# A change to a kernel

A Trainium2 kernel in Tile. Each change is traced through the code before it is run; then its result is given, and at the end why.

## The inputs

From the reference program:

~~~python
D_MODEL = 1024
BATCH = 1
SEQ = 256
DEPTH = 2
N_EVEN = (DEPTH + 1) // 2
N_ODD = DEPTH // 2
D_FF = 2816
N_MOD = 9
EPS = 1e-6
ATT_HEADS = 4
ATT_QK_DIM = 64
ATT_V_DIM = 2 * ATT_QK_DIM
QK_COLS = ATT_HEADS * 2 * ATT_QK_DIM
ATT_WIDTH = ATT_HEADS * ATT_V_DIM
Q_BLOCK = 128
POOL_WINDOWS = (2, 4, 8, 16)
POOL_GROUPS = len(POOL_WINDOWS)
POOL_WIDTH = D_MODEL // 2
POOL_GROUP_DIM = POOL_WIDTH // POOL_GROUPS
AB_IN_WIDTH = 2 * QK_COLS + ATT_WIDTH + POOL_WIDTH
MIX_WIDTH = ATT_WIDTH + POOL_WIDTH
CONV_WIDTH = D_MODEL
CONV_K = 3
kernel_name = "hybrid_diffattn_pool_shortconv_macaron_adaln"
_drawn_inputs = setup_inputs
def setup_inputs(seed: int = 0) -> dict:
    key = jax.random.key(seed)
    ks = jax.random.split(key, 24)
    f32 = jnp.float32
    def nrm(k, shape, scale):
        return jax.random.normal(k, shape, f32) * scale
    D = D_MODEL
    return {
        "x": nrm(ks[0], (BATCH, SEQ, D), 1.0),
        "c": nrm(ks[1], (BATCH, D), 1.0),
        "norm_g": 1.0 + nrm(ks[2], (DEPTH, 3, D), 0.05),
        "w_ada": nrm(ks[3], (DEPTH, D, N_MOD * D), D ** -0.5),
        "b_ada": nrm(ks[4], (DEPTH, N_MOD * D), 0.02),
        "ffn_wg": nrm(ks[5], (DEPTH, 2, D, D_FF), D ** -0.5),
        "ffn_wu": nrm(ks[6], (DEPTH, 2, D, D_FF), D ** -0.5),
        "ffn_wd": nrm(ks[7], (DEPTH, 2, D_FF, D), D_FF ** -0.5),
        "w_in_ab": nrm(ks[8], (N_EVEN, D, AB_IN_WIDTH), D ** -0.5),
        "qk_norm_g": 1.0 + nrm(ks[9], (N_EVEN, 2, ATT_QK_DIM), 0.05),
        "lambda_q1": nrm(ks[10], (N_EVEN, ATT_QK_DIM), 0.1),
        "lambda_k1": nrm(ks[11], (N_EVEN, ATT_QK_DIM), 0.1),
        "lambda_q2": nrm(ks[12], (N_EVEN, ATT_QK_DIM), 0.1),
        "lambda_k2": nrm(ks[13], (N_EVEN, ATT_QK_DIM), 0.1),
        "subln_g": 1.0 + nrm(ks[14], (N_EVEN, ATT_V_DIM), 0.05),
        "pool_w": nrm(ks[15], (N_EVEN, POOL_GROUPS, POOL_GROUP_DIM, POOL_GROUP_DIM), POOL_GROUP_DIM ** -0.5),
        "pool_scale": 1.0 + nrm(ks[16], (N_EVEN, POOL_WIDTH), 0.1),
        "w_out_ab": nrm(ks[17], (N_EVEN, MIX_WIDTH, D), MIX_WIDTH ** -0.5),
        "w_in_c": nrm(ks[18], (N_ODD, D, 3 * CONV_WIDTH), D ** -0.5),
        "conv_w": nrm(ks[19], (N_ODD, CONV_K, CONV_WIDTH), CONV_K ** -0.5),
        "w_out_c": nrm(ks[20], (N_ODD, CONV_WIDTH, D), CONV_WIDTH ** -0.5),
    }
def setup_inputs(seed=0):
    import zlib
    import numpy as np
    out = dict(_drawn_inputs(seed))
    spreads = {}
    factors = {'qk_norm_g': 4.14, 'lambda_q1': 8.0, 'lambda_q2': 3.016, 'subln_g': 2.844}
    for name, (base, spread) in spreads.items():
        noise = np.random.default_rng([zlib.crc32(name.encode()), seed]).standard_normal(out[name].shape)
        drawn = base * np.exp(spread * noise) if base else spread * noise
        out[name] = __import__('jax').numpy.asarray(drawn.astype(out[name].dtype))
    for name, factor in factors.items():
        out[name] = (out[name] * factor).astype(out[name].dtype)
    return out
~~~

## The kernel

This version passes the check below. Parts that the changes do not touch are left out, as marked.

~~~python
import math
from contextlib import ExitStack
import concourse.bass as bass
import concourse.tile as tile
from concourse import mybir
from concourse.masks import make_identity
from concourse._compat import with_exitstack
F32 = mybir.dt.float32
F32R = mybir.dt.float32r
BF16 = mybir.dt.bfloat16
I32 = mybir.dt.int32
AF = mybir.ActivationFunctionType
ALU = mybir.AluOpType
AX = mybir.AxisListType
PSUM = bass.MemoryType.PSUM
ENG = mybir.EngineType
P = 128
D = 1024
T = 256
TX = T + 2
KT = D // P
# ... lines 22 to 30 left out
UBUF = 5
HBUF = 6
POOL_EVERY = 4
RAW_UNITS = 7
WARM = 3
NEG = -1.0e30
ADAB, RAWB = 4, 4
RATE, LATENCY = 0.36e6, 2.0
COST, COST_MM, BURST = 0.6, 0.109, 1.5
LANDED = 8.0
ODELAY = (3, 1)
DTICK = 1.0
# ... lines 43 to 48 stand in the diff
        self.pe, self.raw, self.post, self.lo, self.ticks, self.enter = pe, raw, post, lo, ticks, enter
        self.cost = (COST if raw is None else 24 * COST_MM) if cost is None else cost * COST_MM
        self.away, self.keep, self.hold, self.w = None, keep, 0.0, None
@with_exitstack
def trunk(ctx: ExitStack, tc: tile.TileContext, x, c, norm_g, w_ada, b_ada, ffn_wg, ffn_wu, ffn_wd,
          w_in_ab, qk_norm_g, lambda_q1, lambda_k1, lambda_q2, lambda_k2, subln_g, pool_w,
          pool_scale, w_out_ab, w_in_c, conv_w, w_out_c, out):
    nc = tc.nc
    const = ctx.enter_context(tc.tile_pool(name="const", bufs=1))
    rawp = ctx.enter_context(tc.tile_pool(name="rawp", bufs=RAWB))
    unitp = ctx.enter_context(tc.tile_pool(name="unitp", bufs=UBUF))
    hp = ctx.enter_context(tc.tile_pool(name="hp", bufs=1))
    scr = ctx.enter_context(tc.tile_pool(name="scr", bufs=2))
    adap = ctx.enter_context(tc.tile_pool(name="adap", bufs=ADAB))
    ps_u = ctx.enter_context(tc.tile_pool(name="ps_u", bufs=3, space=PSUM))
    ps_m = ctx.enter_context(tc.tile_pool(name="ps_m", bufs=1, space=PSUM))
    ps_a = ctx.enter_context(tc.tile_pool(name="ps_a", bufs=4, space=PSUM))
    ctx.enter_context(tc.manual_schedule(engines={ENG.PE, ENG.DVE, ENG.Activation, ENG.Pool, ENG.SP}))
    count = [0]
    def nm(s):
        count[0] += 1
        return f"{s}_{count[0]}"
    def banks2(tag):
        return [bank(ps_a, "acc") for _ in range(2)]
    def bank(pool, tag):
        if tag == "misc":
            pay()
        return pool.tile([P, 512], F32, name=nm(tag), tag=tag)
    stack = [None]
    def phase(name):
        if stack[0] is not None:
            stack[0].__exit__(None, None, None)
        stack[0] = tc.tile_pool(name=nm(name), bufs=1, reuse_waits="tile")
        return stack[0].__enter__()
    owed, background = [], []
    def pay():
        while owed:
            owed.pop()()
    c_sb = const.tile([P, KT], F32, name="c_sb")
    nc.sync.dma_start(out=c_sb, in_=c[0].rearrange("(p k) -> p k", k=KT))
    cact = const.tile([P, KT], F32, name="cact")
    nc.scalar.activation(out=cact, in_=c_sb, func=AF.Silu)
    ident = const.tile([P, P], F32, name="ident")
    make_identity(nc, ident)
    fold = const.tile([P, 64], F32, name="fold")
    nc.vector.tensor_tensor(out=fold, in0=ident[:, 0:64], in1=ident[:, 64:P], op=ALU.add)
    ones = const.tile([P, P], F32, name="ones")
    nc.gpsimd.memset(ones, 1.0)
    params = const.tile([P, 2 * P], F32, name="params")
    nb = NMOD * KT
    NOFF = nb
    BOFF = (0, P)
    COFF, PSOFF, SBOFF, QOFF = P + nb, P + nb + 24, P + nb + 28, P + nb + 29
# ... lines 102 to 107 left out
    def ada_reduce(pt, raw, h, n=P):
        nc.vector.tensor_reduce(out=raw[:, 4 * h:4 * h + 4], in_=pt[:, 0:4 * n].rearrange("p (t k) -> p t k", t=4),
                                axis=AX.X, op=ALU.add)
    def ada_turn(acc, pt, m=None):
        m = ident if m is None else m
        n = m.shape[1]
        for t in range(4):
            nc.tensor.matmul(pt[:, t * n:(t + 1) * n], lhsT=acc[:, t * P:(t + 1) * P], rhs=m, start=True, stop=True,
                             is_transpose=n == P, skip_group_check=True)
    def ada_done(layer, i, raw):
        m = const.tile([P, KT], F32, name=nm("mod"))
        b0 = BOFF[layer] + i * KT
        nc.vector.tensor_tensor(out=m, in0=raw, in1=params[:, b0:b0 + KT], op=ALU.add)
        mods[(layer, i)] = m
    def ada_mac(acc, w, k):
        if k == 0:
            nc.vector.tensor_scalar(out=acc, in0=w, scalar1=cact[:, 0:1], scalar2=None, op0=ALU.mult)
        else:
# ... lines 126 to 149 stand in the diff
        landed[0] = max(landed[0], clock[0]) + words * P * 4 / RATE
        return landed[0] + LATENCY
    def fetch():
        while pieces and len(fetched) < ADAB:
            layer, i, k = pieces.pop(0)
# ... lines 155 to 173 stand in the diff
        pay()
    need = [0]
    def schedule(upto, rate):
        def go():
            need[0] = upto
            pace[:] = rate
        return go
    def scale_vec(layer, j):
        v = const.tile([P, KT], F32, name=nm("gsc"))
        g0 = NOFF + (layer * 3 + j) * KT
        nc.vector.scalar_tensor_tensor(out=v, in0=mods[(layer, 3 * j + 1)], scalar=1.0,
# ... lines 185 to 192 left out
    def load_raw(src, nk, ncol):
        t = rawp.tile([P, SLOT], F32, name=nm("raw"), tag="raw")
# ... lines 195 to 197 left out
    class Load:
        def __init__(self, src, nk, ncol):
            self.args, self.v = (src, nk, ncol), None
        def get(self):
            if self.v is None:
# ... lines 203 to 212 left out
    def mm(ps, w, xs, start, stop, ks=None):
        wh, wl = w
        ks = range(len(xs)) if ks is None else ks
# ... lines 216 to 223 left out
    def split_act(pool, src, tag):
        hi = pool.tile([P, T], F32R, name=nm("ah"), tag=f"{tag}h")
        lo = pool.tile([P, T], F32R, name=nm("al"), tag=f"{tag}l")
        nc.scalar.copy(hi, src)
        def low():
            nc.vector.tensor_tensor(out=lo, in0=src, in1=hi.bitcast(F32), op=ALU.subtract)
        return (hi, lo), low
    steps, splits, lead_loads = [], [], []
    done = [0, 0, 0]
    def add(step):
        steps.append(step)
        return step
# ... lines 236 to 241 left out
    def home(s):
        if s.away is not None and HBUF:
            return s.away["pool"], "dw", HBUF
        return unitp, "w", UBUF
    def split_high(until):
        while done[0] < len(splits) and splits[done[0]].at + splits[done[0]].hold <= until:
            s = splits[done[0]]
            pool, tag, bufs = home(s)
            if live.get(tag, 0) >= bufs:
                break
            live[tag] = live.get(tag, 0) + 1
            r = s.raw()
            size = math.prod(r.shape[1:])
            hi = pool.tile([P, 1024 if s.away is None else size], F32R, name=nm("wh"), tag=tag + "h", bufs=bufs)
            nc.scalar.copy(shaped(hi, r), r)
            s.w = (r, hi)
            done[0] += 1
    def split_low(until, pool_until):
        while done[1] < done[0]:
            s = splits[done[1]]
            pool = (done[1] + 1) % POOL_EVERY == 0 if s.lo is None else s.lo == "pool"
            if s.at + s.hold > (pool_until if pool else until):
                break
            r, hi = s.w
            mem, tag, bufs = home(s)
            size = math.prod(r.shape[1:])
            lo = mem.tile([P, 1024 if s.away is None else size], F32R, name=nm("wl"), tag=tag + "l", bufs=bufs)
            done[1] += 1
            eng = nc.gpsimd if pool else nc.vector
            eng.tensor_tensor(out=shaped(lo, r), in0=r, in1=shaped(hi, r).bitcast(F32), op=ALU.subtract)
            s.w = [v[:, 0:size].rearrange("p (a b) -> p a b", a=r.shape[1]) for v in (hi, lo)]
    def plan():
        t = 0.0
        for s in steps:
            s.at = t
            t += s.cost
            if s.raw is not None:
                splits.append(s)
    def run():
        later, order, left, freed = {}, [], {}, {}
        for s in steps:
            if s.raw is not None:
                if s.raw.load not in left:
                    order.append(s.raw.load)
                    left[s.raw.load] = 0
                left[s.raw.load] += 1
        ahead = [0, 0]
        def loads():
            for d in splits[ahead[1]:done[1]]:
                left[d.raw.load] -= 1
            ahead[1] = done[1]
            while ahead[0] < len(order) and (ahead[0] < RAWB or left[order[ahead[0] - RAWB]] == 0):
                order[ahead[0]].get()
                ahead[0] += 1
        for i, s in enumerate(steps):
            clock[0] = s.at
            if s.enter is not None:
                s.enter()
            pay()
            split_high(s.at + LEAD[0])
            split_low(s.at + LEAD[1], s.at + LEAD[2])
            loads()
            for f in later.pop(i, ()):
                f()
            s.pe(s.w) if s.raw is not None else s.pe()
            if s.raw is not None:
                freed.setdefault(i + s.keep, []).append(home(s)[1])
            s.w = None
            for tag in freed.pop(i, ()):
# ... lines 311 to 318 stand in the diff
    def rsqrt(v, w, pool):
        s = scr.tile([P, 16], I32, name=nm("rs_s"), tag="rs_t")[:, 0:w]
        y = scr.tile([P, 16], F32, name=nm("rs_y"), tag="rs_y")[:, 0:w]
        t = scr.tile([P, 16], F32, name=nm("rs_t"), tag="rs_t")[:, 0:w]
        eng = nc.gpsimd if pool else nc.vector
        nc.vector.tensor_scalar(out=s, in0=v.bitcast(I32), scalar1=1, scalar2=None, op0=ALU.logical_shift_right)
        eng.tensor_scalar(out=y.bitcast(I32), in0=s, scalar1=-1.0, scalar2=float(0x5F3759DF),
                          op0=ALU.mult, op1=ALU.add)
        eng.tensor_scalar(out=v, in0=v, scalar1=-0.5, scalar2=None, op0=ALU.mult)
        for _ in range(3):
            eng.tensor_tensor(out=t, in0=y, in1=y, op=ALU.mult)
            eng.tensor_tensor(out=t, in0=t, in1=v, op=ALU.mult)
# ... lines 331 to 336 left out
    def mean_rsqrt(src, w, n, pool=False):
        v = scr.tile([P, 16], F32, name=nm("var"), tag="var")[:, 0:w]
        if pool:
            nc.scalar.activation(out=v, in_=src, func=AF.Identity, scale=1.0 / n, bias=eps)
# ... lines 341 to 343 left out
    class Norm:
# ... lines 345 to 351 left out
        def prepare(self, d):
            if self.gsc is None:
                self.vectors()
            hi = hp.tile([P, TX], F32R, name=nm("xh"), tag=f"g{d}h")
            lo = hp.tile([P, TX], F32R, name=nm("xl"), tag=f"g{d}l")
            s2 = self.sh[:, d:d + 1].to_broadcast([P, 2])
            nc.scalar.copy(hi[:, T:TX], s2)
            nc.vector.tensor_tensor(out=lo[:, T:TX], in0=s2, in1=hi[:, T:TX].bitcast(F32), op=ALU.subtract)
            self.xs[d] = (hi, lo)
        def square(self, d):
            if self.s is None:
                self.s = scr.tile([P, T], F32, name=nm("ssum"), tag="ssum", bufs=1)
# ... lines 364 to 368 left out
        def take(self, d):
            g = self.gsc[:, d:d + 1]
            hi, lo = self.xs[d]
            q = self.square(d)
            nc.scalar.activation(out=hi[:, 0:T], in_=xt[d], func=AF.Copy, scale=g)
            def rest():
                if q is not None:
                    nc.vector.tensor_tensor(out=self.s, in0=self.s, in1=q, op=ALU.add)
                nc.vector.scalar_tensor_tensor(out=lo[:, 0:T], in0=xt[d], scalar=g,
                                               in1=hi[:, 0:T].bitcast(F32), op0=ALU.mult, op1=ALU.subtract)
            return rest
        def total(self):
            self.pr = bank(ps_m, "misc")
# ... lines 382 to 384 left out
        def chain(self):
            y = mean_rsqrt(self.pr[:, 0:2], 2, D, self.start)
# ... lines 387 to 392 left out
        def spread(self):
            self.pb = bank(ps_m, "misc")
# ... lines 395 to 403 left out
        def tile(self, t, a=None, eng=None):
            a = self.scaled(t) if a is None else a
            g, s = self.gsc[:, t:t + 1], self.sh[:, t:t + 1]
            hi = hp.tile([P, T], F32R, name=nm("ah"), tag=f"h{t}h")
            lo = hp.tile([P, T], F32R, name=nm("al"), tag=f"h{t}l")
            h = scr.tile([P, T], F32, name=nm("nh"), tag="nh")
            (eng or nc.gpsimd).tensor_scalar(out=h, in0=a, scalar1=g, scalar2=s, op0=ALU.mult, op1=ALU.add)
            nc.scalar.activation(out=hi, in_=a, func=AF.Identity, scale=g, bias=s)
            self.hs[t] = (hi, lo)
            def low():
                nc.vector.tensor_tensor(out=lo, in0=h, in1=hi.bitcast(F32), op=ALU.subtract)
            return low
        def tiles(self, ts):
            return [(1, f) for f in [self.tile(t) for t in ts]]
        def raw_steps(self, raws, evac, ticks=0.0):
# ... lines 419 to 424 left out
            def new(i):
# ... lines 426 to 429 left out
                else:
                    st[i] = bank(ps_u, "pu")[:, 0:TX]
            def pe(i):
                def f(w):
                    new(i)
                    if i == 0:
                        st["w0"] = w
                        mm(st[0], w, self.xs, True, False, range(6))
                    elif i == 1:
                        mm(st[1], w, self.xs, True, False, range(6))
                        mm(st[0], st["w0"], self.xs, False, True, range(6, KT))
                        mm(st[1], w, self.xs, False, True, range(6, KT))
                        self.total()
                    elif i == 3:
                        mm(st[3], w, self.xs, True, False, range(4))
                        self.spread()
                        mm(st[3], w, self.xs, False, True, range(4, KT))
                    else:
                        mm(st[i], w, self.xs, True, True)
                return f
            def post(i):
                def f():
                    if i == 1:
                        self.chain()
                    if i < 3:
                        return ()
                    late = []
                    if i == 3:
                        self.keep()
                        late += [(1, f) for f in self.held]
                        for j in range(3):
                            late += value(j)
                    late += value(i)
                    t = 2 * (i - 3)
                    if t < KT:
                        late += self.tiles((t, t + 1))
                    return late
# ... lines 467 to 473 stand in the diff
    def finish_tiles(norm, n):
        return list(range(2 * (n - 3), KT))
    def region(accs, d, dn):
        return [accs[e % 4][:, (e // 4) * T:(e // 4 + 1) * T] for e in range(d, d + dn)]
    def down_steps(box, load, acts, first, last=None, dn=1, k0=0, nk=None, lo=None, prepare=(), ticks=0.6):
        out_ = []
        for d in range(0, KT, dn):
            def pick(v, d=d):
                n = v.shape[1] if nk is None else nk
                return v[:, k0:k0 + n, d * P:(d + dn) * P]
            def pe(w, d=d):
                if "accs" not in box:
                    box["accs"] = banks2("acc") + banks2("acc")
                xs = acts()
                for e, r in enumerate(region(box["accs"], d, dn)):
                    we = [a[:, :, e * P:(e + 1) * P] for a in w]
                    mm(r, we, xs, first and d + e < 4, last is not None)
            def post(d=d):
                late = []
                if last is not None:
                    if "gate" not in box:
                        box["gate"] = last[0]()
                    for e, r in enumerate(region(box["accs"], d, dn)):
                        nc.vector.scalar_tensor_tensor(out=xt[d + e], in0=r, scalar=box["gate"][:, d + e:d + e + 1],
                                                       in1=xt[d + e], op0=ALU.mult, op1=ALU.add)
                    for e in range(dn):
                        more = last[1].take(d + e)
                        late += more if isinstance(more, list) else [(TLATE, more)]
                for p in prepare:
                    for e in range(dn):
                        if (d + e) in p[1]:
                            p[0].prepare(p[1][d + e])
                return late
            out_.append(add(Step(pe, raw=Part(load, pick), post=post, lo=lo, ticks=ticks, cost=3 * dn * (load.args[1] if nk is None else nk))))
        return out_
    def ffn(layer, j, norm, target, chunks=CHUNKS, enter=None):
# ... lines 510 to 513 left out
        for n, f0 in zip(chunks, starts):
            cols = slice(f0 * P, (f0 + n) * P)
            loads.append((Load(wg[:, cols], KT, n * P), Load(wu[:, cols], KT, n * P), Load(wd[cols, :], n, D)))
        if norm.start:
            lead_loads.extend([loads[0][0], loads[0][1], loads[1][0], loads[0][2]])
        def piece(ci, which, f):
            return Part(loads[ci][which], lambda v: v[:, :, f * P:(f + 1) * P])
        def gate_out(ci, f, v, bias=None):
            s = box["pool"].tile([P, T], F32, name=nm("sg"), tag=f"sg{f}")
            if bias is None:
# ... lines 524 to 527 left out
        def up_out(ci, f, v, bias=None):
            s = sgs[ci, f]
            if bias is None:
# ... lines 531 to 535 left out
        def plain(ci, which, f, **kw):
            def pe(w):
                box["pu"] = bank(ps_u, "pu")[:, 0:T]
                mm(box["pu"], w, norm.hs, True, True)
            def post():
                more = (gate_out, up_out)[which](ci, f, box["pu"]) or []
                return more
            return add(Step(pe, raw=piece(ci, which, f), post=post, **kw))
        first_step = len(steps)
# ... lines 545 to 560 left out
        for ci, which, f in order:
            n = chunks[ci]
            if which == 2:
                dn = 2 if n < 4 else 1
                get = lambda ci=ci, n=n: [acts[ci, f] for f in range(n)]
                if ci == last:
                    ds = down_steps(box, loads[ci][2], get, False, (lambda: gate_vec(layer, 2 + 6 * j, True), target),
                                    lo="pool", ticks=0)
                    for d in ds:
                        d.away = box
                    ds[0].enter = flush
# ... lines 572 to 575 left out
            if ci == last and which == 1 and isinstance(target, Norm):
                def post(s=s, old=s.post, a=f * KT // n, b=(f + 1) * KT // n):
                    more = old()
                    for d in range(a, b):
                        target.prepare(d)
                    return more
                s.post = post
                s.enter = flush
            if ci == last and which == 1 and f == n - 1:
                s.ticks = 0
        s0 = steps[first_step]
        def go(old=s0.enter):
            if old is not None:
                old()
            box["pool"] = phase("ffn")
            if enter is not None:
                enter()
        s0.enter = go
    def lead(norm, box, piece, gate_out, order):
# ... lines 595 to 600 left out
        def pe1(w):
            st["pu"] = [bank(ps_u, "pu")[:, 0:T] for i in range(n)]
            for k in range(KT):
                for pu, a in zip(st["pu"], (st["w"], w)):
                    mm(pu, a, norm.hs, k == 0, k == KT - 1, [k])
        def post1():
            for (ci, which, f), pu in zip(head, st["pu"]):
                gate_out(ci, f, pu)
        add(Step(pe0, raw=piece(*head[0]), lo="vector", ticks=0, cost=0, keep=1))
        add(Step(pe1, raw=piece(*head[1]), lo="pool", post=post1, ticks=0, cost=48))
    def attention(layer, norm, target, enter=None):
# ... lines 612 to 614 left out
        lqk = [Load(win[4 * h * P:4 * (h + 1) * P, 0:8 * P], 4, D) for h in range(2)]
        lo_p = Load(w_out_ab[0][4 * P:8 * P, :], 4, D)
        lo_o = Load(w_out_ab[0][0:4 * P, :], 4, D)
        B = {}
        mix = [None] * 8
        heads = {}
        def begin():
            ap = B["ap"] = phase("att")
            if enter is not None:
# ... lines 624 to 633 left out
        def small():
# ... lines 635 to 648 left out
            sgv = B["sgv"] = ap.tile([P, 1], F32, name="sgv")
            nc.vector.tensor_scalar(out=sgv, in0=params[:, SBOFF:SBOFF + 1], scalar1=1.0 - LAM_INIT,
# ... lines 651 to 655 left out
        def evac(i, v, b):
            if i < 4:
                nc.scalar.activation(out=B["us"][:, i, :], in_=v, func=AF.Identity, bias=b)
            else:
                vt = B["ap"].tile([P, T], F32, name=nm("vt"), tag="o", bufs=2)
# ... lines 661 to 664 left out
        s0 = len(steps)
        norm.raw_steps(raws, evac)
        def go(old=steps[s0].enter):
            begin()
        steps[s0].enter = go
        def v_transpose():
            B["v"] = B["ap"].tile([P, 2, 512], F32, name="v", tag="v")
            B["pv"] = bank(ps_m, "misc")
# ... lines 673 to 678 left out
        def token_major(banks, w, k0, first, last, shared=False):
            wh, wl = w
            n = wh.shape[1]
            for kk in range(n):
                hi, lo = norm.hs[k0 + kk]
                for i in range(2):
                    ts = slice(i * P, (i + 1) * P)
                    for a, b in ((hi, wh), (hi, wl), (lo, wh)):
                        nc.tensor.matmul(banks[i], lhsT=a[:, ts], rhs=b[:, kk, :],
                                         start=first and kk == 0 and a is hi and b is wh and not (shared and i),
                                         stop=last and kk == n - 1 and a is lo, skip_group_check=True)
        def pool_sums():
# ... lines 691 to 693 left out
            for g in range(4):
                n, sh = 4 - g, 1 << g
                s1 = ap.tile([P, n, T], F32, name=nm("ps"), tag="p" if g % 2 else "v", bufs=2 if g % 2 else 1)
# ... lines 697 to 708 left out
        def pool_out(e):
            def pe():
                B["pp"] = bank(ps_a, "acc") if e else bank(ps_u, "pu")
                for g in range(2):
                    nc.tensor.matmul(B["pp"][:, g * T:(g + 1) * T], lhsT=B["pw"][:, 2 * e + g, :], rhs=B["dv"][2 * e + g],
                                     start=True, stop=True, skip_group_check=True)
            def post():
                lows = []
                for g in range(2 * e, 2 * e + 2):
                    hi = hp.tile([P, T], F32R, name=nm("ah"), tag=f"g{4 + g}h")
                    lo = hp.tile([P, T], F32R, name=nm("al"), tag=f"g{4 + g}l")
                    s, pp = params[:, PSOFF + g:PSOFF + g + 1], B["pp"][:, (g % 2) * T:(g % 2 + 1) * T]
                    nc.scalar.activation(out=hi, in_=pp, func=AF.Copy, scale=s)
                    def low(hi=hi, lo=lo, s=s, pp=pp):
                        nc.vector.scalar_tensor_tensor(out=lo, in0=pp, scalar=s, in1=hi.bitcast(F32),
                                                       op0=ALU.mult, op1=ALU.subtract)
                    mix[4 + g] = (hi, lo)
                    lows.append((1, low))
                return lows
            return Step(pe, post=post, ticks=0)
        def qk_step(e, u, **kw):
# ... lines 730 to 732 left out
            def pe(w):
                if u == 0:
                    B["qk", e] = banks2("qk")
                token_major(B["qk", e], w, 2 * u, u == 0, u == 3)
            def post():
                if u < 3:
                    return ()
                sqs = []
                for i in range(2):
                    sq = B["ap"].tile([P, 512], F32, name=nm("sqq"), tag="sqq", bufs=2)
                    nc.scalar.activation(out=sq, in_=B["qk", e][i], func=AF.Square)
                    sqs.append(sq)
                def late():
                    ss = scr.tile([P, 16], F32, name=nm("ss"), tag="ss")
                    for i in range(2):
                        nc.vector.tensor_reduce(out=ss[:, 8 * i:8 * i + 8],
                                                in_=sqs[i].rearrange("p (a n) -> p a n", n=QK), axis=AX.X, op=ALU.add)
                    y = mean_rsqrt(ss, 16, QK)
                    for i in range(2):
                        qn = B["ap"].tile([P, 512], F32, name=nm("qn"), tag="sqq", bufs=2)
                        nc.vector.tensor_tensor(out=qn.rearrange("p (a n) -> p a n", n=QK),
                                                in0=B["qk", e][i].rearrange("p (a n) -> p a n", n=QK),
                                                in1=y[:, 8 * i:8 * i + 8].unsqueeze(2).to_broadcast([P, 8, QK]),
                                                op=ALU.mult)
                        B["qn", e, i] = qn
                return [(1 + e, late)]
            return Step(pe, raw=Part(lqk[u // 2], pick), post=post, **kw)
        def qk_turn(e, i):
            def pe():
                B["pt"] = bank(ps_u, "pu") if i else bank(ps_m, "misc")
                for b in range(4):
                    nc.tensor.transpose(out=B["pt"][:, b * P:(b + 1) * P], in_=B["qn", e, i][:, b * P:(b + 1) * P],
                                        identity=ident)
            def post():
                if i == 0:
                    B["qkt", e] = B["ap"].tile([P, 4, T], F32, name=nm("qk"), tag=f"qk{e}")
                for s in range(2):
                    nc.scalar.activation(out=B["qkt", e][:, 2 * s:2 * s + 2, i * P:(i + 1) * P],
                                         in_=B["pt"][:, s * T:(s + 1) * T].rearrange("p (b t) -> p b t", b=2),
                                         func=AF.Copy, scale=params[:, QOFF + s:QOFF + s + 1])
            return Step(pe, post=post, ticks=0)
        def scores(hd):
            e, h = hd // 2, hd % 2
            st = {}
            def pe():
                qk = B["qkt", e]
                st["sc"] = [bank(ps_u, "pu") for j in range(2)]
                for j in range(2):
                    rows, sc = slice(j * QK, (j + 1) * QK), st["sc"][j]
                    for i in range(2):
                        c0, n = i * P, (i + 1) * P
                        nc.tensor.matmul(sc[:, c0:c0 + n], lhsT=qk[rows, h, i * P:(i + 1) * P],
                                         rhs=qk[rows, 2 + h, 0:n], start=True, stop=False, skip_group_check=True)
                        nc.tensor.matmul(sc[:, c0 + n - P:c0 + n], lhsT=B["identb"], rhs=B["mask"],
                                         start=False, stop=True, skip_group_check=True)
            def post():
                p = B["ap"].tile([P, 2, 384], F32, name=nm("p"), tag="p", bufs=2)
# ... lines 790 to 792 left out
                for j in range(2):
# ... lines 794 to 797 left out
                    for i in range(2):
                        nc.scalar.activation(out=p[:, j, i * P:i * P + (i + 1) * P],
                                             in_=st["sc"][j][:, i * P:i * P + (i + 1) * P], func=AF.Exp,
                                             scale=sca, bias=mx[:, j, i:i + 1], accum_out=sm[:, j, i:i + 1])
# ... lines 802 to 809 left out
                def weights():
                    w = B["ap"].tile([P, 384], F32, name=nm("w"), tag="w", bufs=4)
# ... lines 812 to 817 left out
            return Step(pe, post=post, ticks=0)
        def w_turn(hd):
            def pe():
                B["pt"] = bank(ps_u, "pu")
                for b in range(3):
                    nc.tensor.transpose(out=B["pt"][:, b * P:(b + 1) * P], in_=heads["w", hd][:, b * P:(b + 1) * P],
                                        identity=ident)
            def post():
                wt = heads["wt", hd] = B["ap"].tile([P, 384], F32, name=nm("wt"), tag="sqq", bufs=2)
                nc.scalar.copy(wt, B["pt"][:, 0:384])
            return Step(pe, post=post, ticks=0)
        def attend(hd):
            def pe():
                po = B["po"] = bank(ps_u, "pu")[:, 0:T]
                wt, v = heads["wt", hd], B["v"]
                hv = slice(hd * P, (hd + 1) * P)
                nc.tensor.matmul(po[:, 0:P], lhsT=wt[:, 0:P], rhs=v[:, 0, hv], start=True, stop=True,
                                 skip_group_check=True)
                nc.tensor.matmul(po[:, P:T], lhsT=wt[:, P:T], rhs=v[:, 0, hv], start=True, stop=False,
                                 skip_group_check=True)
                nc.tensor.matmul(po[:, P:T], lhsT=wt[:, T:384], rhs=v[:, 1, hv], start=False, stop=True,
                                 skip_group_check=True)
            def post():
                e, h = hd // 2, hd % 2
                o = heads["o", hd] = B["ap"].tile([P, T], F32, name=nm("o"), tag="o", bufs=2)
                nc.scalar.copy(o, B["po"])
                if h == 0:
                    heads["ss", e] = scr.tile([P, 4], F32, name=nm("sso"), tag="sso")
                for i in range(2):
                    q = scr.tile([P, T], F32, name=nm("sq"), tag="sq")
                    nc.scalar.activation(out=q[:, 0:P], in_=o[:, i * P:(i + 1) * P], func=AF.Square,
                                         accum_out=heads["ss", e][:, 2 * h + i:2 * h + i + 1])
                if h == 0:
                    return ()
                def late():
                    y = mean_rsqrt(heads["ss", e], 4, P)
                    for g in range(2):
                        on = heads["on", 2 * e + g] = B["ap"].tile([P, T], F32, name=nm("on"), tag=f"dv{g}")
                        for i in range(2):
                            ts = slice(i * P, (i + 1) * P)
                            nc.vector.tensor_scalar(out=on[:, ts], in0=heads["o", 2 * e + g][:, ts],
                                                    scalar1=y[:, 2 * g + i:2 * g + i + 1], scalar2=None, op0=ALU.mult)
                return [(ODELAY[e], late)]
            return Step(pe, post=post, ticks=0)
        def o_turn(e):
            def pe():
                B["pt"] = bank(ps_m, "misc")
                for g in range(2):
                    for i in range(2):
# ... lines 867 to 880 stand in the diff
                return v[:, 4 * u:4 * u + 4, 2 * P:4 * P]
            def pe(w):
                if u == 0:
                    b = bank(ps_a, "acc")
                    B["vb"] = [b[:, 0:T], b[:, T:2 * T]]
                token_major(B["vb"], w, 4 * u, u == 0, u == 1, shared=True)
            def post():
                if u:
                    for i in range(2):
                        nc.scalar.copy(B["v"][:, i, 2 * P:4 * P], B["vb"][i])
            return Step(pe, raw=Part(lv, pick), post=post, ticks=0)
        def left(a, b):
            return lambda: [(1, f) for f in [norm.tile(t) for t in range(a, b)]]
        def chained(step, *fs):
            old = step.post
            def post():
                more = list((old() if old is not None else None) or ())
                for f in fs:
                    more += f() or ()
                return more
            step.post = post
# ... lines 902 to 907 left out
        add(chained(qk_step(0, 0, lo="vector", ticks=0), left(6, 8)))
        add(chained(qk_step(0, 1, lo="vector"), small, quiet(pool_sums)))
        add(qk_step(0, 2, lo="vector"))
        add(qk_step(0, 3, lo="vector"))
        add(qk_step(1, 0, lo="vector"))
        add(qk_step(1, 1, lo="vector"))
        add(qk_step(1, 2, lo="vector"))
        add(qk_turn(0, 0))
        add(qk_turn(0, 1))
        add(qk_step(1, 3, lo="vector"))
        add(scores(0))
        add(v_step(0))
        add(Step(v_transpose, post=quiet(v_copy), ticks=0))
        add(v_step(1))
        add(scores(1))
        add(pool_out(0))
        add(qk_turn(1, 0))
        add(w_turn(0))
        add(qk_turn(1, 1))
        add(pool_out(1))
        add(attend(0))
        box = {}
        k = len(steps)
        down_steps(box, lo_p, lambda: mix[4:8], True, lo="pool", ticks=DTICK)
# ... lines 932 to 938 stand in the diff
        steps[-4].enter = flush
        k = len(steps)
        down_steps(box, lo_o, lambda: mix[2:4], False, (lambda: gate_vec(layer, 5, False), target), dn=2, k0=2, nk=2,
                   lo="pool", ticks=0)
# ... lines 943 to 948 stand in the diff
        B = {}
        keep, ys = {}, [None] * KT
        def part(f0, m):
            ld = Load(win[:, f0 * P:(f0 + m) * P], KT, m * P)
            return [Part(ld, lambda v, f=f: v[:, :, f * P:(f + 1) * P]) for f in range(m)]
        rc, rb, rx = [part(o, 4) + part(o + 4, 4) for o in (KT, 0, 2 * KT)]
        def c_out(t, v, b=None):
            k = B["cp"].tile([P, T], F32, name=nm("kc"), tag=f"k{t}")
            if b is None:
                nc.scalar.copy(k, v)
            else:
                nc.scalar.activation(out=k, in_=v, func=AF.Identity, bias=b)
            keep["c", t] = k
        def plain(raw, out_, **kw):
            def pe(w):
                B["pu"] = bank(ps_u, "pu")[:, 0:T]
                mm(B["pu"], w, norm.hs, True, True)
            return add(Step(pe, raw=raw, post=lambda: out_(B["pu"]), **kw))
        def b_out(t):
            def f(pu):
                k = keep["b", t] = B["cp"].tile([P, T], F32, name=nm("kb"), tag="kb", bufs=2)
                nc.scalar.copy(k, pu)
            return f
        def x_out(t):
            def f(pu):
                v = B["cp"].tile([P, T], F32, name=nm("cv"), tag="cv", bufs=2)
                y = B["cp"].tile([P, T], F32, name=nm("cy"), tag="cy", bufs=2)
                cw = [params[:, COFF + j * KT + t:COFF + j * KT + t + 1] for j in range(3)]
                nc.vector.tensor_tensor(out=v, in0=pu, in1=keep["c", t], op=ALU.mult)
# ... lines 978 to 989 left out
        s0 = len(steps)
        n = RAW_UNITS
        norm.raw_steps(rc[:n], lambda i, v, b: c_out(i, v, b))
        def go():
            B["cp"] = phase("conv")
            if enter is not None:
                enter()
        steps[s0].enter = go
        for t in range(n, KT):
            plain(rc[t], lambda pu, t=t: c_out(t, pu))
        for t in range(KT):
            plain(rb[t], b_out(t))
            plain(rx[t], x_out(t), ticks=0.5)
        box = {}
        lds = [Load(w_out_c[0][4 * h * P:(4 * h + 4) * P, :], 4, D) for h in range(2)]
        ds = down_steps(box, lds[0], lambda: ys[0:4], True, prepare=[(target, {d: d for d in range(KT)})], ticks=0)
        ds[0].enter = flush
        down_steps(box, lds[1], lambda: ys[4:8], False, (lambda: gate_vec(layer, 5, False), target), lo="pool", ticks=0)
    class Out:
        def __init__(self):
            self.ob = None
        def take(self, d):
            if self.ob is None:
                self.ob = [adap.tile([P, D], F32, name=nm("ob"), tag="adaw") for i in range(2)]
            box = {}
            def turn():
                px = box["px"] = bank(ps_u, "pu")
# ... lines 1017 to 1034 left out
    background.extend((9 * layer + i, ada_steps(layer, i)) for layer in range(2) for i in range(9) if layer or i > 1)
# ... lines 1036 to 1039 left out
    def load_ada(k, n):
        t = rawp.tile([P, SLOT], F32, name=nm("raw"), tag="raw")
        v = t[:, 0:4 * D].rearrange("p (k n) -> p k n", k=2)
        for j in range(0, 2, n):
            nc.sync.dma_start(out=v[:, j:j + n, :], in_=view[:, k + j:k + j + n, 0:2 * D])
        wa.extend([v[:, j, 0:D], v[:, j, D:2 * D]] for j in range(2))
    load_ada(0, 2)
    xr = []
    for i in range(2):
        xx = sp.tile([P, D], F32, name=nm("xin"))
# ... lines 1050 to 1063 left out
    for k in (6, 7):
        wa.append([])
        for i in range(2):
            w = adap.tile([P, D], F32, name=nm("adaw"), tag="adaw")
            nc.sync.dma_start(out=w, in_=view[:, k, i * D:(i + 1) * D])
# ... lines 1069 to 1071 left out
    acc = [sp.tile([P, D], F32, name=f"acc0{i}") for i in range(2)]
    raw = [const.tile([P, KT], F32, name=nm("modr")) for i in range(2)]
    norm = norms[0]
    def macs(ks):
        for k in ks:
            for i in (1, 0):
                ada_mac(acc[i], wa[k][i], k)
    qs = []
    for t in range(KT):
        px = bank(ps_u, "pu")
# ... lines 1082 to 1085 left out
        if q is not None:
# ... lines 1087 to 1094 left out
    pp = bank(ps_m, "misc")
# ... lines 1096 to 1103 left out
    pts = {}
    for i in (1, 0):
        pts[i] = banks2("acc")
        for h in range(2):
            seg = slice(h * 512, (h + 1) * 512)
            ada_mac(acc[i][:, seg], wa[KT - 1][i][:, seg], KT - 1)
            ada_turn(acc[i][:, seg], pts[i][h], fold)
    split_high(0.5)
    for i in (1, 0):
        for h in range(2):
            ada_reduce(pts[i][h], raw[i], h, P // 2)
        ada_done(0, i, raw[i])
# ... lines 1116 to 1118 left out
    for t in range(KT):
        low = norm.tile(t, xn[t], nc.gpsimd if t % 2 else nc.vector)
        if lows:
            lows.pop(0)()
        lows.append(low)
    lows.pop(0)()
# ... lines 1125 to 1151 left out
~~~

## The check

Each version is built for the chip and then run in the instruction-level simulator with its race detector on. The run must end, and the outputs must be finite and agree with the reference within bounds. A version can fail by a data race, a semaphore race, a deadlock, NaN or inf, wrong values, a read of memory that it has not written, or a refusal by the build. The simulator fills memory that was never written with NaN and refuses most reads of bytes that still belong to an earlier tile. Tile gives a tile its slot at its first write; tiles of one tag take their slots in the order in which the code first writes them, while other ready work may be reordered; a deadlock over slots is found when the kernel is built.

## Change 1, to the kernel above

~~~diff
--- before.py
+++ after.py
@@ -43,6 +43,9 @@
 HOLD = (0.0, 0.0, 1.0, 1.0, 1.0, 1.0, 1.0)
 LEAD = (12.0, 8.0, 8.0)
 TLATE = 2
+TURN = (3.0, 5.0)
+RLO = ("pool", "pool", "vector", "vector", "pool", "vector", "vector")
+KEEPD, TURNB = 0, 1
 RATES = ((0, 1.0), (0, 1.0), (0, 1.0), (0, 1.0), (0, 1.0), (0, 0.4))
 class Step:
     def __init__(self, pe, raw=None, post=None, lo=None, ticks=1.0, enter=None, cost=None, keep=0):
@@ -126,24 +129,23 @@
             nc.vector.scalar_tensor_tensor(out=acc, in0=w, scalar=cact[:, k:k + 1], in1=acc,
                                            op0=ALU.mult, op1=ALU.add)
     def ada_steps(layer, i):
-        acc = None
+        acc = adap.tile([P, D], F32, name=nm("acc"), tag="acc", bufs=1)
         for k in range(KT):
-            if k == 0:
-                acc = adap.tile([P, D], F32, name=nm("acc"), tag="acc", bufs=1)
             ada_mac(acc, fetched.pop(0)[1], k)
             fetch()
-            yield k + 1 < KT
-        yield False
+            if k + 1 < KT:
+                yield None
         raw = const.tile([P, KT], F32, name=nm("modr"))
+        t = clock[0]
         for h in range(2):
-            pt = bank(ps_m, "misc")
+            yield t + TURN[h]
+            pt = bank(ps_u, "pu") if h and TURNB else bank(ps_m, "misc")
             ada_turn(acc[:, h * 512:(h + 1) * 512], pt)
             def reduce(pt=pt, h=h):
                 ada_reduce(pt, raw, h)
                 if h:
                     ada_done(layer, i, raw)
             owed.append(reduce)
-            yield h == 1
     clock, landed = [0.0], [0.0]
     fetched, pieces = [], [(layer, i, k) for layer in range(2) for i in range(NMOD) if layer or i > 1 for k in range(KT)]
     def transfer(words):
@@ -155,19 +157,20 @@
             w = adap.tile([P, D], F32, name=nm("adaw"), tag="adaw")
             nc.sync.dma_start(out=w, in_=w_ada[layer].rearrange("(p k) n -> p k n", k=KT)[:, k, i * D:(i + 1) * D])
             fetched.append((transfer(D), w))
-    pace, mac = [0.0, 0.0], [True]
+    pace, due = [0.0, 0.0], [None]
     def advance():
-        n = next(background[0][1], None)
-        if n is None:
+        try:
+            due[0] = next(background[0][1])
+        except StopIteration:
             background.pop(0)
-        else:
-            mac[0] = n
-        return n is not None
+            due[0] = None
     def tick(n):
         pace[0] = min(pace[0] + pace[1] * n, BURST)
-        while background and pace[0] >= 1.0 and not (mac[0] and fetched and fetched[0][0] > clock[0]):
-            if advance():
-                pace[0] -= 1.0
+        if background and due[0] is not None and due[0] <= clock[0]:
+            advance()
+        while n and background and due[0] is None and pace[0] >= 1.0 and fetched[0][0] <= clock[0]:
+            advance()
+            pace[0] -= 1.0
     def flush():
         while background and background[0][0] <= need[0]:
             advance()
@@ -311,8 +314,8 @@
                 live[tag] -= 1
             for delay, f in s.post() or () if s.post is not None else ():
                 later.setdefault(i + delay, []).append(f)
-            if s.ticks:
-                tick(s.ticks)
+            clock[0] += s.cost
+            tick(s.ticks)
         for i in sorted(later):
             for f in later[i]:
                 f()
@@ -467,7 +470,7 @@
                 return f
             self.held = []
             for i, raw in enumerate(raws):
-                add(Step(pe(i), raw=raw, post=post(i), lo=("pool", "vector", "pool", "vector", "pool")[i] if i < 5 else "vector",
+                add(Step(pe(i), raw=raw, post=post(i), lo=RLO[i],
                          ticks=ticks, keep=int(i == 0), cost=(18, 30)[i] if i < 2 else 24))
                 steps[-1].hold = HOLD[i]
             return st
@@ -867,14 +870,16 @@
                         nc.tensor.transpose(out=B["pt"][:, g * T + i * P:g * T + (i + 1) * P],
                                             in_=heads["on", 2 * e + g][:, i * P:(i + 1) * P], identity=ident)
             def post():
+                pts = [B["pt"][:, g * T:(g + 1) * T] for g in range(2)]
                 for g in range(2):
                     hi = hp.tile([P, T], F32R, name=nm("ah"), tag=f"h{2 * e + g}h")
+                    nc.scalar.activation(out=hi, in_=pts[g], func=AF.Copy, scale=B["sgv"])
+                    mix[2 * e + g] = [hi, None]
+                for g in range(2):
                     lo = hp.tile([P, T], F32R, name=nm("al"), tag=f"h{2 * e + g}l")
-                    pt = B["pt"][:, g * T:(g + 1) * T]
-                    nc.scalar.activation(out=hi, in_=pt, func=AF.Copy, scale=B["sgv"])
-                    nc.vector.scalar_tensor_tensor(out=lo, in0=pt, scalar=B["sgv"], in1=hi.bitcast(F32),
+                    nc.vector.scalar_tensor_tensor(out=lo, in0=pts[g], scalar=B["sgv"], in1=mix[2 * e + g][0].bitcast(F32),
                                                    op0=ALU.mult, op1=ALU.subtract)
-                    mix[2 * e + g] = (hi, lo)
+                    mix[2 * e + g][1] = lo
             return Step(pe, post=post, ticks=0)
         def v_step(u):
             def pick(v):
@@ -932,7 +937,7 @@
         ds = steps[k:]
         del steps[k:]
         order = [ds[0], w_turn(1), scores(2), attend(1), ds[1], scores(3), ds[2], ds[3], w_turn(2), ds[4], attend(2),
-                 o_turn(0), ds[5], w_turn(3), ds[6], attend(3), ds[7]]
+                 o_turn(0), ds[5], w_turn(3)] + ([ds[6]] if KEEPD < 2 else []) + [attend(3)] + ([ds[7]] if KEEPD < 1 else [])
         steps.extend(order)
         down_steps(box, lo_o, lambda: mix[0:2], False, dn=2, k0=0, nk=2, lo="pool",
                    prepare=[(target, {d: d for d in range(KT)})], ticks=0)
@@ -943,6 +948,7 @@
         last2 = steps[k:]
         del steps[k:]
         steps.append(o_turn(1))
+        steps.extend(ds[8 - KEEPD:])
         steps.extend(last2)
     def conv(layer, norm, target, enter=None):
         win = w_in_c[0]
~~~

### Trace

1. Hunks in order.
 - Constants `TURN`, `RLO`, `KEEPD, TURNB = 0, 1`.
 - `ada_steps`: `acc` created earlier; yields become `None` or a time; the second half-turn takes `ps_u` tag "pu" instead of `ps_m` "misc".
 - `advance`/`tick`: `mac` replaced by `due`; a due turn is emitted without pace.
 - `run`: `clock[0] += s.cost`, and `tick` is called even for `ticks=0`.
 - `raw_steps`: engine of the low half from `RLO[i]`.
 - `o_turn`: both highs first, then both lows; `mix` entries become lists.
 - Attention order: `ds[6]`, `ds[7]` conditional, plus `ds[8 - KEEPD:]`.

2. Generator by hand. First `next`: `acc` is made, mac k=0 pops `fetched`, `fetch()` refills, `yield None`. The eighth `next` does mac k=7, makes `raw`, sets t, and yields t+3.0. The ninth emits turn 0, owes reduce 0, and yields t+5.0. The tenth emits turn 1, owes reduce 1, and ends; `advance` pops the entry and sets `due` to None. There are 8 macs and two turns, as before. `acc` has bufs=1, and the next generator's first write comes after both turns are written, so its slot wait has all its readers ahead of it. Closed.

3. Can `fetched[0][0]` index an empty list? The read is reached only with `due` None, background left and pace at least 1.0. In that state the next generator action is a mac, and pieces follow the same layer, i, k order as `background`. Each pop is followed by `fetch()`. The start of fetching is in lines left out, but the first mac has always needed `fetched.pop(0)` to succeed. Closed by `background` and `due[0] is None` standing before the read and by the refill.

4. Reduce order. `pay` uses `owed.pop()`, last in first out. Previously turn 1 called `bank(ps_m, "misc")`, which paid reduce 0 first. Now `bank(ps_u, "pu")` does not pay. If both are owed, reduce 1 runs first and its `ada_done` reads all 8 columns of `raw` while columns 0:4 are unwritten. Can both be owed at once?
 - In `tick`: the `if` advances once. After turn 0 `due` is t+5.0, so the `while` does not run. `run` calls `pay()` in the next step before anything else ticks. Reduce 0 is thus written before turn 1.
 - In `flush`: the `while` advances with no pay between the two turns. If an entry with index `<= need[0]` has not yet passed turn 0, both reduces are owed and the fault occurs. It also occurs if turn 0 came in the tick just before a step whose `enter` is `flush`, since `s.enter()` precedes `pay()`.
 So the question is whether `flush` ever finds work.

5. Supply against demand. Background entries are 2..17, and each takes 8 pace units. The first ffn has 44 gate and up steps; about 41 of them tick 1.0, and the down steps before the last chunk tick 0.6. With an unknown chunking that adds around 20, so roughly 60 units. Each entry also waits at least 5 µs in `tick`, about two steps of 24 × 0.109 = 2.6 µs or more, in which `BURST` loses one to two units. That gives between six and seven entries.
 Bandwidth check: 66 units of 2.6 µs are about 172 µs. At 0.36e6 bytes per µs that is 62 MB; weights take 3 × 1024 × 2816 × 4 = 34.6 MB. The 27 MB left are about 52 pieces of 524,288 bytes, again about six entries.

6. Demand: the first ffn needs gate 2 and the vectors 3 and 4 of its target, three entries. Attention needs 5, 6 and 7, six in all, and adds 7 ticking `qk_step`s plus 8 of `DTICK` before its flush. The next ffn needs up to 10 with another six entries of supply, and the first ffn of layer 1 needs up to 13, by when nearly all are done. By these numbers each flush finds its entries finished. The values given to `schedule` are left out, so a larger `upto` cannot be excluded. The suspicion stays as a risk and not a finding.

7. The "pu" bank: three slots. Can a turn wait for a bank whose reader is written later? Plain ffn and conv steps read "pu" in their own post. `scores` takes two and reads them in post. `pool_out(0)` leaves one bank for a low one step later. With three slots, one held bank does not block. `lead` holds two, read in `post1`.
 In `raw_steps` the values of st[0..2] are read only in post(3), and part of `new` is left out, so several "pu" may be held there. Is a turn pending then? Before it come down steps with `ticks=0`, which cannot start macs but now do fire due turns: eight steps of `3 * dn * n * 0.109`, about 10 µs for n=4, more than the 5 µs of `TURN[1]`. After attention the two `lo_o` groups give 8 steps of 1.3 µs. The pending turns are out before the raw steps. If an ffn passes ticks to its raw steps, the hidden lines decide; in the printed default `ticks=0.0` nothing starts.

8. The "misc" bank: turn 0 in a tick follows a post. `self.pr` is read by `chain` in post(1), `v_transpose` by `v_copy` in post, and `o_turn` reads `B["pt"]` in post. Each next taker calls `pay()` first, so reduce 0 is written before the slot is reused. No cycle.

9. PE writes and DVE reads of the new bank: `ada_turn` writes [P, 512] fp32, 2048 bytes, exactly one bank. The four transposes are disjoint ranges with `start=True`; nothing accumulates, so the clearing of written bits over a whole bank, which the Trainium skill's PSUM page describes, harms nothing. `ada_reduce` runs on the Vector engine, which may read PSUM. Tile orders the two.

10. `clock[0] += s.cost` is undone at the next step by `clock[0] = s.at`, and `plan` gives the same sum. It feeds only emission decisions and `transfer`.

11. `RLO` has seven entries like `HOLD`, already indexed by i, so no index error. The moved low halves read SBUF raw tiles and highs only, legal on GpSimd; Tile carries the waits.

12. `o_turn`: `pts` are captured at post, both from `B["pt"]`. Highs are written by ScalarE into tags h{2e+g}h; lows read PSUM and the same highs. `mix[2e+g][1] = lo` is set before the step returns, and `lambda: mix[0:2]` is evaluated in a later pe. A list of two unpacks as the tuple did, and `sgv` stays [P, 1].

13. Attention order: `KEEPD < 2` and `KEEPD < 1` hold, so `ds[6]`, `attend(3)`, `ds[7]` stand as before, and `ds[8:]` is empty. `steps[-4].enter` sees the same list.

14. Weighing. The riskiest new access is `ada_done`'s read of `raw` after the unpaid "pu" turn; it is harmless while turns come from `tick`, closed by `pay()` in each trip of `run`, and harmful only if a flush has work. The estimate says the macs run ahead of every flush. Next is the "pu" slot during raw steps, closed by the down steps that fire pending turns. The forecast is a pass, with the first risk ending as a read of unwritten columns.

Verdict before the run: it passes the check (chance of passing: 72 in 100).

### Result

The version read memory that it had not written, or went out of bounds.

~~~text
RuntimeError: Attempt to read data for sbuf tensor modr_715_3864 (id: 634) accessed memory that's partially uninitialized
~~~

## Trying a fix

Step 4 found it. The name modr_715_3864 carries the prefix nm("modr") gives raw in ada_steps, the tile ada_done reads; the message names neither instruction nor columns. The repair must keep reduces in order at every payment, so pay should take the oldest.

~~~diff
--- before.py
+++ after.py
@@ -87,5 +87,5 @@
     def pay():
         while owed:
-            owed.pop()()
+            owed.pop(0)()
     c_sb = const.tile([P, KT], F32, name="c_sb")
     nc.sync.dma_start(out=c_sb, in_=c[0].rearrange("(p k) -> p k", k=KT))
~~~

With pop(0), reduce 0 fills columns 0:4 before reduce 1 fills 4:8 and calls ada_done, also when flush left both owed. No tile or slot is added. At most one background pu bank stays owed, since the next misc turn pays it. The remaining risks are a left-out user of owed that relied on the reverse order, and a pu wait or wrong value hidden by the first fault; both seem small. Chance of passing: 86 in 100.

The patched version passed the check.

The run confirms the order of payment as the cause: the one changed line in `pay` lets the check pass; the patched version was not run on a chip. The patch cures the fault and keeps every part of the change. The message does not tell which flush left both reduces owed, and the values given to `schedule` are left out. The prefix `modr` also names the two opening `raw` tiles, so it alone does not point to `ada_steps`. A `pay()` before each `advance()` in `flush`'s loop would be another place to mend; one only after it would miss a reduce 0 that a tick had left owed.

## Why change 1 failed

The rule comes from the code: the order of emission decides what a read depends on, so a write emitted after its reader cannot supply it. Before the change both half-turns took `bank(ps_m, "misc")`, and `bank` calls `pay()` for that tag, so the first reduce was emitted before the second was owed, and the reversed order of `pay` could do no harm.

A chip would be harmed: the add would read whatever those SBUF bytes held and give a wrong modulation vector (not run).

The trace in hindsight. Step 4 found the mechanism exactly. Step 5 then argued it away with an estimate of supply, step 6 closed with "each flush finds its entries finished", and step 14 rested the forecast on "the macs run ahead of every flush". The first of these statements is false: without work for a flush the two reduces could not both be owed. That estimate assumed a chunk count, guessed the values of `upto`, which step 6 itself says are left out, and checked the landing of the pieces only as a total of bandwidth, while `tick` gates each mac on `fetched[0][0] <= clock[0]`. Step 6 says "each flush" but counts no demand for the flush on `ds[0]` in `conv` or for the last ffn. `flush` exists to finish entries that the ticks left over. A reversed stack whose protection the change removed should have decided the forecast.

Step 5's "two steps of 24 × 0.109 = 2.6 µs" per entry is sound arithmetic but does not show that macs kept pace. Step 7's claim that pending turns are out before the raw steps rests on other numbers, the cost of the down steps against `TURN[1]`, and the failure does not contradict it.

To carry over. When a change moves one allocation off the path that drained deferred work as a side effect, check the order in which the deferred list is then run, and where that order matters, treat a loop that can queue two entries without draining as reachable unless the code rules it out.
